# A change to a kernel

A Trainium2 kernel in Tile for eight cores. Each change is traced through the code before it is run; then its result is given, and at the end why.

## The inputs

From the reference program:

~~~python
D_MODEL = 1024
BATCH = 1
SEQ = 256
DEPTH = 1
N_META = 16
CONV_CH = D_MODEL
CONV_WIDTH = 31
RET_HEADS = 4
RET_DK = 256
RET_DV = 512
RET_CHUNK = 128
ROPE_BASE = 10000.0
COLS_CONV = 2 * CONV_CH
COLS_Q = RET_HEADS * RET_DK
COLS_K = RET_HEADS * RET_DK
COLS_V = RET_HEADS * RET_DV
COLS_G = RET_HEADS * RET_DV
COLS_GATE = 2 * D_MODEL
PROJ_COLS = COLS_CONV + COLS_Q + COLS_K + COLS_V + COLS_G + COLS_GATE
N_EXPERTS = 32
TOP_K = 4
D_EXPERT = D_MODEL
SWIGLU_LIMIT = 7.0
SWIGLU_ALPHA = 1.702
EXPERT_BLOCK = 128
EPS = 1e-5
kernel_name = "hybrid_conv_retention_moe_block"
_drawn_inputs = setup_float32
def setup_float32(seed: int = 0) -> dict:
    key = jax.random.key(0)
    ks = jax.random.split(key, 24)
    f32 = jnp.float32
    nrm = lambda k, shape, scale: jax.random.normal(k, shape, f32) * scale
    gain = lambda k, shape: 1.0 + 0.02 * jax.random.normal(k, shape, f32)
    return {
        "x": jax.random.normal(ks[0], (BATCH, SEQ, D_MODEL), f32),
        "meta_tokens": nrm(ks[1], (N_META, D_MODEL), 1.0),
        "norm_mix_w": gain(ks[2], (DEPTH, D_MODEL)),
        "w_in": nrm(ks[3], (DEPTH, D_MODEL, PROJ_COLS), D_MODEL ** -0.5),
        "conv_dw_w": nrm(ks[4], (DEPTH, CONV_WIDTH, CONV_CH), CONV_WIDTH ** -0.5),
        "conv_dw_b": nrm(ks[5], (DEPTH, CONV_CH), 0.02),
        "conv_ln_w": gain(ks[6], (DEPTH, CONV_CH)),
        "conv_ln_b": nrm(ks[7], (DEPTH, CONV_CH), 0.02),
        "w_conv_out": nrm(ks[8], (DEPTH, CONV_CH, D_MODEL), CONV_CH ** -0.5),
        "b_conv_out": nrm(ks[9], (DEPTH, D_MODEL), 0.02),
        "ret_gn_w": gain(ks[10], (DEPTH, RET_HEADS * RET_DV)),
        "w_ret_out": nrm(ks[11], (DEPTH, RET_HEADS * RET_DV, D_MODEL), (RET_HEADS * RET_DV) ** -0.5),
        "w_mix_out": nrm(ks[12], (DEPTH, D_MODEL, D_MODEL), D_MODEL ** -0.5),
        "norm_ffn_w": gain(ks[13], (DEPTH, D_MODEL)),
        "w_router": nrm(ks[14], (DEPTH, D_MODEL, N_EXPERTS), D_MODEL ** -0.5),
        "b_router": nrm(ks[15], (DEPTH, N_EXPERTS), 0.01),
        "w_gate_up": nrm(ks[16], (DEPTH, N_EXPERTS, D_MODEL, 2 * D_EXPERT), D_MODEL ** -0.5),
        "b_gate_up": nrm(ks[17], (DEPTH, N_EXPERTS, 2 * D_EXPERT), 0.02),
        "w_down": nrm(ks[18], (DEPTH, N_EXPERTS, D_EXPERT, D_MODEL), D_EXPERT ** -0.5),
        "b_down": nrm(ks[19], (DEPTH, N_EXPERTS, D_MODEL), 0.02),
        "norm_final_w": gain(ks[20], (D_MODEL,)),
    }
def setup_float32(seed=0):
    import zlib
    import numpy as np
    out = dict(_drawn_inputs(seed))
    spreads = {}
    factors = {'b_gate_up': 5.497, 'b_down': 6.367, 'norm_final_w': 2.958}
    for name, (base, spread) in spreads.items():
        noise = np.random.default_rng([zlib.crc32(name.encode()), seed]).standard_normal(out[name].shape)
        drawn = base * np.exp(spread * noise) if base else spread * noise
        out[name] = __import__('jax').numpy.asarray(drawn.astype(out[name].dtype))
    for name, factor in factors.items():
        out[name] = (out[name] * factor).astype(out[name].dtype)
    return out
def setup_inputs():
    return {k: jnp.asarray(v).astype(jnp.bfloat16) for k, v in setup_float32(0).items()}
~~~

## The kernel

This version passes the check below. Parts that the changes do not touch are left out, as marked.

~~~python
import numpy as np
import concourse.bass as bass
from concourse import mybir
BF = mybir.dt.bfloat16
F16 = mybir.dt.float16
F32 = mybir.dt.float32
ALU = mybir.AluOpType
ACTF = mybir.ActivationFunctionType
ALL = ("core_a", "core_b", "hbm")
GROUPS = [list(range(8))]
EPS = 1e-5
CAP = 64
RING_A = 23
RING_B = 10
DEPTH = 4
def input_shard_spec():
    return {
        "conv_dw_w": (None, None, ALL),
        "conv_dw_b": (None, ALL),
        "conv_ln_w": (None, ALL),
        "conv_ln_b": (None, ALL),
        "w_conv_out": (None, None, ALL),
# ... lines 23 to 42 left out
    pack = np.concatenate([tri, zed, same, iota, selc.reshape(128, 256)], axis=1).astype(np.float16)
    inv = 10000.0 ** (-np.arange(0, 256, 2, dtype=np.float64) / 256)
    ang = inv[:, None] * np.arange(272, dtype=np.float64)[None, :]
    rot = np.concatenate([np.cos(ang), np.sin(ang)], axis=1).astype(np.float16)
# ... lines 47 to 55 left out
    selr = np.zeros((4, 16, 2, 128), np.float32)
# ... lines 57 to 59 left out
    selr = selr.reshape(64, 256).astype(np.float16)
    return ident.astype(np.float16), pack, rot, decay, selr
def kernel(tc, ins, outs):
    nc = tc.nc
    V, S, G, T = nc.vector, nc.scalar, nc.gpsimd, nc.tensor
# ... lines 65 to 69 left out
    c_rot = nc.inline_tensor(rot_np, name="c_rot_tab")
    c_dec = nc.inline_tensor(decay_np, name="c_dec_tab")
    c_selr = nc.inline_tensor(selr_np, name="c_selr_tab")
    pid = nc.sync.partition_id()
# ... lines 74 to 81 left out
    ):
        def bank(dtype=F32, shape=None):
            return pp.tile(shape or [128, 512], dtype, name="b", tag="b")
        p_recv = keep.tile([128, 2, 1024], F16, name="p_recv")
        x_mine = keep.tile([128, 256], F16, name="x_mine")
        x_all = keep.tile([128, 2, 1024], F16, name="x_all")
        g_mine = keep.tile([32, 32], F32, name="g_mine")
        g_all = keep.tile([128, 2, 32], F32, name="g_all")
        q_recv = keep.tile([128, 2, 1024], F16, name="q_recv")
        o_mine = keep.tile([128, 256], BF, name="o_mine")
        o_all = keep.tile([128, 2, 1024], BF, name="o_all")
        h1 = keep.tile([128, 256], F32, name="h1")
        ident16 = keep.tile([128, 128], F16, name="ident16")
        pack = keep.tile([128, 816], F16, name="pack")
        tri16 = pack[:, 0:128]
        zed = pack[:, 128:368]
        same16 = pack[:, 368:496]
# ... lines 99 to 101 left out
        mx = mix_pool.__enter__()
        x_sb = mx.tile([128, 2, 1024], BF, name="x_sb")
        m_sb = mx.tile([16, 1024], BF, name="m_sb")
        diag = mx.tile([128, 31, 128], BF, name="diag")
        rot = mx.tile([128, 2, 272], F16, name="rot")
        hnT = mx.tile([128, 8, 272], F16, name="hnT")
        dec = mx.tile([128, 3, 256], F16, name="dec")
        kT = mx.tile([128, 2, 272], F16, name="kT")
        qT = mx.tile([128, 2, 256], F16, name="qT")
        str_send = mx.tile([2, 512], BF, name="str_send")
        str_recv = mx.tile([16, 2, 256], BF, name="str_recv")
        stc_send = mx.tile([2, 512], BF, name="stc_send")
        stc_recv = mx.tile([16, 2, 256], BF, name="stc_recv")
        yg_mine = mx.tile([128, 512], F16, name="yg_mine")
        yg_all = mx.tile([128, 8, 512], F16, name="yg_all")
        u_mine = mx.tile([128, 256], F16, name="u_mine")
        u_all = mx.tile([128, 8, 256], F16, name="u_all")
        p_send = mx.tile([128, 2, 1024], F16, name="p_send")
        throttled = []
        def load(out, in_):
            d = nc.sync.dma_start(out=out, in_=in_)
            if len(throttled) >= DEPTH:
                tc.add_manual_dep(d.ins, throttled[-DEPTH].ins.name, sync_dep, reason="pace the loads")
            throttled.append(d)
            return d
        chunks = [0]
        def chunk():
            n = chunks[0]
            chunks[0] += 1
            if n < RING_A + 8 or (n - RING_A - 8) % (RING_A + RING_B) >= RING_B:
                return ring.tile([128, 2048], BF, name="wc", tag="wc")
            return ring2.tile([128, 2048], BF, name="wd", tag="wd")
        def load_cols(first):
            c = chunk()
            cv = c[:].rearrange("p (k n) -> p k n", k=8)
            for h in range(2):
                load(cv[:, 4 * h:4 * h + 4, :], w_in[:, 4 * h:4 * h + 4, bass.ds(first, 256)])
            return cv
        def load_cols2(first, second):
            c = chunk()
            cv = c[:].rearrange("p (k n) -> p k n", k=8)
            load(cv[:, :, 0:128], w_in[:, :, bass.ds(first, 128)])
            load(cv[:, :, 128:256], w_in[:, :, bass.ds(second, 128)])
            return cv
# ... lines 146 to 164 left out
        ) as cc:
            S.dma_start(out=ident16[:], in_=c_id[:, :])
            S.preload_act_table(ACTF.Tanh)
# ... lines 168 to 171 left out
            vec = mx.tile([43, 128], BF, name="vec")
            vec2 = mx.tile([64, 128], BF, name="vec2")
            G.dma_start(out=vec[35:43, :], in_=ins["norm_mix_w"][0].rearrange("(t p) -> t p", p=128))
# ... lines 175 to 179 left out
            gnb = mx.tile([128, 2], BF, name="gnb")
            wk_c = load_cols(3072 + head * 256)
            wq_c = load_cols(2048 + head * 256)
            load(rot[:].rearrange("p a b -> p (a b)"), c_rot[:, :])
            wv_c = load_cols(4096 + pid * 256)
            load(dec[:].rearrange("p j i -> p (j i)"), c_dec[bass.ds(head * 128, 128), :])
            wab_c = load_cols2(pid * 128, 1024 + pid * 128)
            load(pack[:], c_pack[:, :])
            selr = mx.tile([16, 2, 128], F16, name="selr")
# ... lines 189 to 201 left out
            x_own = keep.tile([128, 256], BF, name="x_own")
# ... lines 203 to 205 left out
            wffn = keep.tile([128, 256], BF, name="wffn")
            wfin = keep.tile([128, 256], BF, name="wfin")
            wr_bf = mx.tile([128, 8, 32], BF, name="wr_bf")
            br = mx.tile([32, 32], BF, name="br")
            bd = keep.tile([128, 512], BF, name="bd")
            def late_loads():
                G.dma_start(out=gnb[:], in_=ins["ret_gn_w"][0].rearrange("(p t) -> p t", t=2))
                G.dma_start(out=vec2[:], in_=ins["b_gate_up"][0].rearrange("e (t p) -> (e t) p", p=128))
                for dst, src in ((wffn, ins["norm_ffn_w"][0]), (wfin, ins["norm_final_w"])):
                    for j in range(2):
                        G.dma_start(out=dst[64 * j:64 * j + 64, :],
                                    in_=src.rearrange("(q f) -> q f", q=4).unsqueeze(1).to_broadcast([4, 16, 256]))
                G.dma_start(out=wr_bf[:], in_=ins["w_router"][0].rearrange("(k p) e -> p k e", p=128))
                G.dma_start(out=br[:], in_=ins["b_router"][:, :].to_broadcast([32, 32]))
                G.dma_start(out=bd[0:4, :], in_=ins["b_down"][0, :, 0:512])
                G.dma_start(out=bd[64:68, :], in_=ins["b_down"][0, :, 512:1024])
            ordered = tc.manual_schedule(engines={mybir.EngineType.PE, mybir.EngineType.Activation, mybir.EngineType.DVE, mybir.EngineType.Pool})
            ordered.__enter__()
            ones16 = keep.tile([128, 128], F16, name="ones16")
            V.memset(ones16[:], 1.0)
            onec = mx.tile([128, 2, 2], F16, name="onec")
# ... lines 227 to 229 left out
            mhalf = keep.tile([128, 1], F32, name="mhalf")
            V.memset(mhalf[:], -0.5)
            identb = mx.tile([128, 128], BF, name="identb")
# ... lines 233 to 236 left out
            up = mx.tile([128, 286], F16, name="up")
            V.memset(up[:, 0:14], 0.0)
            ss = mx.tile([128, 3], F32, name="ss")
            rs = mx.tile([128, 3], F32, name="rs")
            vt = keep.tile([128, 43], F32, name="vt")
            bgu = keep.tile([128, 64], F32, name="bgu")
            srcs = [(x_sb[:, 0, :], 128, 16), (x_sb[:, 1, :], 128, 144), (m_sb[:], 16, 0)]
            for t, (src, n, off) in enumerate(srcs):
# ... lines 245 to 250 left out
            vps = bank(BF, [128, 1024])
            T.transpose(vps[:, 0:43], vec[:], identb[0:43, 0:43])
            V.tensor_copy(out=vt[:], in_=vps[:, 0:43])
            dwb, lnw, lnb, bco = (vt[:, 31 + i:32 + i] for i in range(4))
            nmw = vt[:, 35:43]
            for t, (src, n, off) in enumerate(srcs):
                xn = mx.tile([128, 1024], F16, name="xn", tag="xn", bufs=3)
                V.tensor_scalar(xn[0:n, :], src, rs[0:n, t:t + 1], None, ALU.mult)
                tp = bank(F16, [128, 1024])
                tpv = tp[:, 0:8 * n].rearrange("p (k t) -> p k t", k=8)
                for k in range(8):
                    T.transpose(tpv[:, k, :], xn[0:n, 128 * k:128 * k + 128], ident16[0:n, 0:n])
                kv = 5 if n == 128 else 8
                V.tensor_tensor(hnT[:, 0:kv, off:off + n], tpv[:, 0:kv, :],
                                nmw[:, 0:kv].unsqueeze(2).to_broadcast([128, kv, n]), ALU.mult)
                for k in range(kv, 8):
                    S.activation(hnT[:, k, off:off + n], tpv[:, k, :], ACTF.Copy, scale=nmw[:, k:k + 1])
            for lo in range(0, 31, 4):
                hi = min(lo + 4, 31)
                G.tensor_tensor(
# ... lines 271 to 276 left out
            def proj(out, wcv, cols, t0, t1):
                for k in range(8):
                    T.matmul(out, lhsT=wcv[:, k, cols], rhs=hnT[:, k, t0:t1], start=k == 0, stop=k == 7)
            lo_c, hi_c = slice(0, 128), slice(128, 256)
            ev_c, od_c = slice(0, 256, 2), slice(1, 256, 2)
            def rotary(dst, z1, z2, t0, n):
                tmp = [mx.tile([128, 272], F32, name=f"rt{i}", tag="rtmp", bufs=4) for i in range(4)]
                c, s = rot[:, 0, t0:t0 + n], rot[:, 1, t0:t0 + n]
                V.tensor_tensor(tmp[0][:, 0:n], z1, c, ALU.mult)
                V.tensor_tensor(tmp[1][:, 0:n], z2, s, ALU.mult)
                G.tensor_tensor(dst[:, 0, 0:n], tmp[0][:, 0:n], tmp[1][:, 0:n], ALU.subtract)
                V.tensor_tensor(tmp[2][:, 0:n], z2, c, ALU.mult)
                V.tensor_tensor(tmp[3][:, 0:n], z1, s, ALU.mult)
                V.tensor_tensor(dst[:, 1, 0:n], tmp[2][:, 0:n], tmp[3][:, 0:n], ALU.add)
            zk1, zk2 = bank(), bank()
            proj(zk1[:, 0:272], wk_c, lo_c, 0, 272)
            proj(zk2[:, 0:272], wk_c, hi_c, 0, 272)
            rotary(kT, zk1[:, 0:272], zk2[:, 0:272], 0, 272)
            zq = bank()
            proj(zq[:, 0:256], wq_c, lo_c, 16, 272)
            proj(zq[:, 256:512], wq_c, hi_c, 16, 272)
            rotary(qT, zq[:, 0:256], zq[:, 256:512], 16, 256)
            vT = mx.tile([128, 3, 256], F16, name="vT")
            vp, vp2 = bank(), bank()
            for o, t0, n in ((vp[:, 0:256], 16, 128), (vp[:, 256:512], 144, 128), (vp2[0:16, 0:256], 0, 16)):
                for k in range(8):
                    T.matmul(o, lhsT=hnT[:, k, t0:t0 + n], rhs=wv_c[:, k, :], start=k == 0, stop=k == 7)
            S.activation(vT[:, 0:2, :], vp[:].rearrange("p (t n) -> p t n", t=2), ACTF.Copy)
            S.activation(vT[0:16, 2, :], vp2[0:16, 0:256], ACTF.Copy)
            za, zb = bank(), bank()
            proj(zb[:, 0:272], wab_c, hi_c, 0, 272)
            proj(za[:, 0:272], wab_c, lo_c, 0, 272)
            tb_ = mx.tile([128, 272], F32, name="tb_")
            S.activation(tb_[:], zb[:, 0:272], ACTF.Tanh, scale=0.5)
            V.scalar_tensor_tensor(up[:, 14:286], tb_[:], 1.0, za[:, 0:272], ALU.add, ALU.mult)
            sT = mx.tile([128, 3, 256], F16, name="sT")
            sp1, sp2 = bank(), bank()
            for o, t0, n in ((sp1[:, 0:256], 16, 128), (sp1[:, 256:512], 144, 128), (sp2[0:16, 0:256], 0, 16)):
                for d in range(2):
                    T.matmul(o, lhsT=kT[:, d, t0:t0 + n], rhs=qT[:, d, :], start=d == 0, stop=d == 1)
            V.scalar_tensor_tensor(
                sT[:, 0:2, :].rearrange("p t n -> p (t n)"), sp1[:], 1.0 / 16,
                dec[:, 0:2, :].rearrange("p t n -> p (t n)"), ALU.mult, ALU.mult,
            )
            V.scalar_tensor_tensor(sT[0:16, 2, :], sp2[0:16, 0:256], 1.0 / 16, dec[0:16, 2, :], ALU.mult, ALU.mult)
            yp = bank()
            for m in range(2):
                o = yp[:, 256 * m:256 * m + 256]
                for t, n in ((0, 128), (1, 128), (2, 16)):
                    T.matmul(o, lhsT=vT[0:n, t, m:256:2], rhs=sT[0:n, t, :], start=t == 0, stop=t == 2)
            y32 = mx.tile([128, 512], F32, name="y32")
            ysq = mx.tile([128, 512], BF, name="ysq")
            y16 = mx.tile([128, 512], BF, name="y16")
            S.activation(ysq[:], yp[:], ACTF.Square)
            V.tensor_copy(out=y16[:], in_=yp[:])
            S.activation(y32[:], yp[:], ACTF.Copy)
            def stats(parts, send, recv, sem):
                stp = bank()
                for i, (s, r) in enumerate(parts):
                    T.matmul(stp[0:2, 0:256], lhsT=onec[:, s, :], rhs=r, start=i == 0, stop=i == len(parts) - 1)
                V.tensor_copy(out=send[:, 0:256], in_=stp[0:2, 0:256])
                V.tensor_tensor(send[:, 256:512], stp[0:2, 0:256], send[:, 0:256], ALU.subtract)
                cc.remote_dma_broadcast_einops(recv[:].rearrange("p h n -> p (h n)"), send[:], remote_sem=sem,
                                               repeat="R s f -> S (R s) f")
                cc.wait_inc(sem, 16, acquire=[recv[:]])
            stats([(0, y16[:, 0:256]), (0, y16[:, 256:512]), (1, ysq[:, 0:256]), (1, ysq[:, 256:512])],
                  str_send, str_recv, cc.sems[0])
            cp = bank()
            for i in range(31):
                T.matmul(cp[:, 0:256], lhsT=diag[:, i, :], rhs=up[:, i:i + 256], start=i == 0, stop=i == 30)
            c16t = mx.tile([128, 256], F16, name="c16t")
            csq = mx.tile([128, 256], BF, name="csq")
            S.activation(csq[:], cp[:, 0:256], ACTF.Square, bias=dwb, scale=0.5)
            V.tensor_scalar(c16t[:], cp[:, 0:256], 0.5, dwb, ALU.mult, ALU.add)
            stats([(0, c16t[:]), (1, csq[:])], stc_send, stc_recv, cc.sems[1])
            wr = mx.tile([128, 8, 32], F32, name="wr")
            G.tensor_copy(out=wr[:], in_=wr_bf[:])
            same32 = keep.tile([128, 128], F32, name="same32")
            G.tensor_copy(out=same32[:], in_=same16)
            id32 = mx.tile([128, 128], F32, name="id32")
            G.tensor_copy(out=id32[:], in_=ident16[:])
            vps2 = bank(BF, [128, 1024])
            T.transpose(vps2[:, 0:64], vec2[:], identb[0:64, 0:64])
            S.activation(bgu[:], vps2[:, 0:64], ACTF.Copy)
            zg = bank()
            proj(zg[:, 0:256], wg_c, ev_c, 16, 272)
            proj(zg[:, 256:512], wg_c, od_c, 16, 272)
            tg = mx.tile([128, 512], F32, name="tg")
            S.activation(tg[:], zg[:], ACTF.Tanh, scale=0.5)
            sg = mx.tile([128, 512], F32, name="sg")
            V.scalar_tensor_tensor(sg[:], tg[:], 1.0, zg[:], ALU.add, ALU.mult)
            zt = bank()
            proj(zt[:, 0:256], wgt_c, lo_c, 16, 272)
            proj(zt[:, 256:512], wgt_c, hi_c, 16, 272)
            tgt = mx.tile([128, 512], F32, name="tgt")
            S.activation(tgt[:], zt[:], ACTF.Tanh, scale=0.5)
            S.preload_act_table_set("natural_log_exp_and_others")
            def norm_stats(recv, selm):
                bp = bank()
                for s in range(2):
                    for hl in range(2):
                        T.matmul(bp[:, 256 * s:256 * s + 256], lhsT=selm[:, s, :], rhs=recv[:, hl, :], start=hl == 0, stop=hl == 1)
                msq = mx.tile([128, 256], F32, name="msq", tag="msq", bufs=2)
                S.activation(msq[:], bp[:, 0:256], ACTF.Square)
                var = mx.tile([128, 256], F32, name="var", tag="var", bufs=2)
                V.scalar_tensor_tensor(var[:], bp[:, 256:512], EPS, msq[:], ALU.add, ALU.subtract)
                S.activation(var[:], var[:], ACTF.Ln)
                rstd = mx.tile([128, 256], F32, name="rstd", tag="rstd", bufs=2)
                S.activation(rstd[:], var[:], ACTF.Exp, scale=-0.5)
                return bp, rstd
            gn05 = mx.tile([128, 2], F32, name="gn05")
            V.tensor_scalar(gn05[:], gnb[:], 0.5, None, ALU.mult)
            bp, rstd = norm_stats(str_recv, selr)
            yn = mx.tile([128, 2, 256], F32, name="yn")
            V.tensor_tensor(yn[:], y32[:].rearrange("p (t n) -> p t n", t=2),
                            bp[:, 0:256].unsqueeze(1).to_broadcast([128, 2, 256]), ALU.subtract)
            for m in range(2):
                V.scalar_tensor_tensor(sg[:, 256 * m:256 * m + 256], sg[:, 256 * m:256 * m + 256],
                                       gn05[:, m:m + 1], yn[:, m, :], ALU.mult, ALU.mult)
            V.tensor_tensor(yg_mine[:].rearrange("p (t n) -> p t n", t=2), sg[:].rearrange("p (t n) -> p t n", t=2),
                            rstd[:].unsqueeze(1).to_broadcast([128, 2, 256]), ALU.mult)
            cc.remote_dma_broadcast_einops(yg_all[:], yg_mine[:], remote_sem=cc.sems[2], repeat="R p f -> S p R f")
            cc.wait_inc(cc.sems[2], 16, acquire=[yg_all[:]])
            bp, rstd = norm_stats(stc_recv, selc)
            cn = mx.tile([128, 256], F32, name="cn")
            V.tensor_tensor(cn[:], c16t[:], bp[:, 0:256], ALU.subtract)
            V.tensor_tensor(cn[:], cn[:], rstd[:], ALU.mult)
            cl = mx.tile([128, 256], F32, name="cl")
            V.tensor_scalar(cl[:], cn[:], lnw, lnb, ALU.mult, ALU.add)
            ce = mx.tile([128, 256], F32, name="ce")
            V.tensor_scalar(ce[:], cl[:], -40.0, None, ALU.max)
            S.activation(ce[:], ce[:], ACTF.Exp, scale=-1.0)
            S.activation(ce[:], ce[:], ACTF.Ln, bias=1.0)
            S.activation(ce[:], ce[:], ACTF.Exp, scale=-1.0)
# ... lines 411 to 413 left out
            bo, bo2 = bank(), bank()
            for r in range(16):
                T.matmul(bo[:, 0:256], lhsT=wro[:, r // 2, r % 2, :],
                         rhs=yg_all[:, r // 2, 256 * (r % 2):256 * (r % 2) + 256], start=r == 0, stop=r == 15)
            m2 = mx.tile([128, 256], F32, name="m2")
            V.scalar_tensor_tensor(m2[:], tgt[:, 256:512], 1.0, bo[:, 0:256], ALU.add, ALU.mult)
            for r in range(8):
                T.matmul(bo2[:, 0:256], lhsT=wco[:, r, :], rhs=u_all[:, r, :], start=r == 0, stop=r == 7)
            m1 = mx.tile([128, 256], F32, name="m1")
            mg = mx.tile([128, 256], F16, name="mg")
            V.tensor_scalar(tgt[:, 0:256], tgt[:, 0:256], 1.0, None, ALU.add)
            V.scalar_tensor_tensor(m1[:], bo2[:, 0:256], bco, tgt[:, 0:256], ALU.add, ALU.mult)
            V.tensor_tensor(mg[:], m1[:], m2[:], ALU.add)
            for j in range(2):
                for f in range(2):
                    o = bank()
                    T.matmul(o[:], lhsT=mg[:, 128 * j:128 * j + 128], rhs=wmx[:, 512 * f:512 * f + 512], start=True, stop=True)
                    if f:
                        S.activation(p_send[:, j, 512 * f:512 * f + 512], o[:], ACTF.Copy, scale=0.5)
                    else:
                        V.tensor_scalar(p_send[:, j, 512 * f:512 * f + 512], o[:], 0.5, None, ALU.mult)
            cc.remote_dma_broadcast_einops(p_recv[:], p_send[:], remote_sem=cc.sems[4], rearrange="R (S i) j f -> S (R i) j f")
            cc.wait_inc(cc.sems[4], 16, acquire=[p_recv[:]])
            def reduce_rows(recv):
                o = bank()
                rf = recv[:].rearrange("p j f -> p (j f)")
                for c in range(8):
                    T.matmul(o[:, 0:256], lhsT=zed[:, 112 - 16 * c:240 - 16 * c], rhs=rf[:, 256 * c:256 * c + 256], start=c == 0, stop=c == 7)
                return o
            def inv_rms(pool, h):
                jk = pool.tile([128, 256], F16, name="jk")
                sq = pool.tile([128, 3], F32, name="sq")
                S.activation(jk[:], h, ACTF.Square, accum_out=sq[:, 0:1])
                o2 = bank()
                T.matmul(o2[:, 0:1], lhsT=same32[:], rhs=sq[:, 0:1], start=True, stop=True)
                V.tensor_scalar(sq[:, 1:2], o2[:, 0:1], 1.0 / 1024, EPS, ALU.mult, ALU.add)
                G.tensor_tensor(sq[:, 2:3], sq[:, 1:2], mhalf[:], ALU.pow)
                return sq[:, 2:3]
            o = reduce_rows(p_recv)
            V.tensor_tensor(h1[:], o[:, 0:256], x_own[:], ALU.add)
            r2 = inv_rms(mx, h1[:])
            hn2 = mx.tile([128, 256], F32, name="hn2")
# ... lines 456 to 463 left out
            h2T = mx.tile([128, 2, 4, 32], F32, name="h2T")
# ... lines 465 to 470 left out
            lo = mx.tile([32, 32], F32, name="lo")
            V.tensor_tensor(lo[:], lp[0:32, 0:32], br[:], ALU.add)
            t8 = mx.tile([32, 8], F32, name="t8")
            V.max(t8[:], lo[:])
            nm = mx.tile([32, 1], F32, name="nm")
            V.tensor_scalar(nm[:], t8[:, 0:1], -1.0, None, ALU.mult)
            ex = mx.tile([32, 32], F32, name="ex")
            S.activation(ex[:], lo[:], ACTF.Exp, bias=nm[:])
            V.memset(t8[:, 4:8], 3.0e38)
            lr = mx.tile([32, 32], F32, name="lr")
            V.match_replace(lr[:], t8[:], lo[:], -3.0e38)
            em = mx.tile([32, 32], F32, name="em")
            es = mx.tile([32, 2], F32, name="es")
# ... lines 484 to 494 left out
            ):
                experts = [load_expert(e) for e in range(4)]
                g4 = mo.tile([128, 2, 4], F32, name="g4")
                V.tensor_copy(out=g4[:], in_=g_all[:, :, bass.ds(pid_v * 4, 4)])
                mk = mo.tile([128, 2, 4], F16, name="mk")
# ... lines 500 to 504 left out
                posm = mo.tile([128, 2, 4], F32, name="posm")
                V.scalar_tensor_tensor(posm[:].rearrange("p j e -> p (j e)"), pos[:, 0:8], 1.0,
                                       mk[:].rearrange("p j e -> p (j e)"), ALU.add, ALU.mult)
                oh = mo.tile([128, 2, 4, CAP], F16, name="oh")
# ... lines 509 to 511 left out
                xg = mo.tile([128, 8, 4 * CAP], F16, name="xg")
# ... lines 513 to 524 left out
                ohg = mo.tile([128, 2, 4, 2, CAP], F16, name="ohg")
# ... lines 526 to 529 left out
                gt = mo.tile([128, 4, 2, 128], F16, name="gt")
                g4h = mo.tile([128, 2, 128], F16, name="g4h")
# ... lines 532 to 534 left out
                gb = mo.tile([128, 2, 128], F16, name="gb")
                def combine_weights():
                    gps = bank(F16, [128, 1024])
                    for e in range(4):
                        for j in range(2):
                            T.transpose(gps[:, 128 * (2 * e + j):128 * (2 * e + j) + 128],
                                        ohg[:, j, e, :, :].rearrange("p d s -> p (d s)"), ident16[:])
                    S.activation(gt[:].rearrange("p e j t -> p (e j t)"), gps[:], ACTF.Copy, scale=0.5)
                    bps = bank(F16, [128, 1024])
                    for j in range(2):
                        T.transpose(bps[:, 128 * j:128 * j + 128], g4h[:, j, :], ident16[:])
                    S.activation(gb[:].rearrange("p j t -> p (j t)"), bps[:, 0:256], ACTF.Copy)
                oo = {}
                def combine(e, ysb):
                    for j in range(2):
                        for dh in range(2):
                            r0 = 64 * dh
                            if e == 0:
                                oo[j, dh] = bank()
                                T.matmul(oo[j, dh][:], lhsT=gb[r0:r0 + 4, j, :], rhs=bd[r0:r0 + 4, :], start=True, stop=False)
                        for dh in range(2):
                            r0 = 64 * dh
                            T.matmul(oo[j, dh][:], lhsT=gt[r0:r0 + 64, e, j, :], rhs=ysb[r0:r0 + 64, :], start=False, stop=e == 3)
                pending = []
                for e in range(4):
                    gu, dn = experts[e]
                    act = mo.tile([128, 8, CAP], F16, name="act", tag="act", bufs=2)
# ... lines 562 to 572 left out
                    for hh in range(2):
                        ov = uv_[hh]
                        gb_, ub_ = (bgu[:, 16 * e + 8 * c + 4 * hh:16 * e + 8 * c + 4 * hh + 4].unsqueeze(2).to_broadcast([128, 4, CAP]) for c in range(2))
                        gv = mo.tile([128, 4, CAP], F32, name="gv", tag="gv", bufs=2)
                        uv = mo.tile([128, 4, CAP], F32, name="uv", tag="uv", bufs=2)
                        th = mo.tile([128, 4, CAP], F32, name="th", tag="th", bufs=2)
# ... lines 579 to 590 left out
                    ysb = mo.tile([128, 512], F16, name="ysb", tag="ysb", bufs=4)
# ... lines 592 to 597 left out
                op = mo.tile([128, 2, 1024], F16, name="op")
# ... lines 599 to 604 left out
                h2 = mo.tile([128, 256], F32, name="h2")
# ... lines 606 to 613 left out
~~~

## The check

Each version is built for the chip and then run in the instruction-level simulator with its race detector on. The run must end, and the outputs must be finite and agree with the reference within bounds. A version can fail by a data race, a semaphore race, a deadlock, NaN or inf, wrong values, a read of memory that it has not written, or a refusal by the build. The simulator fills memory that was never written with NaN and refuses most reads of bytes that still belong to an earlier tile. Tile gives a tile its slot at its first write; tiles of one tag take their slots in the order in which the code first writes them, while other ready work may be reordered; a deadlock over slots is found when the kernel is built.

## Change 1, to the kernel above

~~~diff
--- before.py
+++ after.py
@@ -164,26 +164,27 @@
             sems=10,
         ) as cc:
             S.dma_start(out=ident16[:], in_=c_id[:, :])
-            S.preload_act_table(ACTF.Tanh)
+            S.preload_act_table_set("natural_log_exp_and_others")
             xv = ins["x"][0].rearrange("(j p) d -> p j d", p=128)
             load(x_sb[:, 0, :], xv[:, 0, :])
             load(x_sb[:, 1, :], xv[:, 1, :])
             load(m_sb[:], ins["meta_tokens"][:, :])
             vec = mx.tile([43, 128], BF, name="vec")
+            vecn = mx.tile([8, 128], BF, name="vecn")
             vec2 = mx.tile([64, 128], BF, name="vec2")
-            G.dma_start(out=vec[35:43, :], in_=ins["norm_mix_w"][0].rearrange("(t p) -> t p", p=128))
+            G.dma_start(out=vecn[:], in_=ins["norm_mix_w"][0].rearrange("(t p) -> t p", p=128))
             G.dma_start(out=vec[0:31, :], in_=ins["conv_dw_w"][0])
             G.dma_start(out=vec[31:32, :], in_=ins["conv_dw_b"][:, :])
             G.dma_start(out=vec[32:33, :], in_=ins["conv_ln_w"][:, :])
             G.dma_start(out=vec[33:34, :], in_=ins["conv_ln_b"][:, :])
             G.dma_start(out=vec[34:35, :], in_=ins["b_conv_out"][:, :])
             gnb = mx.tile([128, 2], BF, name="gnb")
+            wab_c = load_cols2(1024 + pid * 128, pid * 128)
             wk_c = load_cols(3072 + head * 256)
+            load(rot[:].rearrange("p a b -> p (a b)"), c_rot[:, :])
             wq_c = load_cols(2048 + head * 256)
-            load(rot[:].rearrange("p a b -> p (a b)"), c_rot[:, :])
             wv_c = load_cols(4096 + pid * 256)
             load(dec[:].rearrange("p j i -> p (j i)"), c_dec[bass.ds(head * 128, 128), :])
-            wab_c = load_cols2(pid * 128, 1024 + pid * 128)
             load(pack[:], c_pack[:, :])
             selr = mx.tile([16, 2, 128], F16, name="selr")
             load(selr[:].rearrange("p s m -> p (s m)"), c_selr[bass.ds(head * 16, 16), :])
@@ -236,11 +237,18 @@
                 T.matmul(warm[:, 0:128], lhsT=ones16[:], rhs=ones16[:], start=True, stop=True)
             up = mx.tile([128, 286], F16, name="up")
             V.memset(up[:, 0:14], 0.0)
+            def fill(n):
+                f = bank()
+                for _ in range(n):
+                    T.matmul(f[:, 0:368], lhsT=ones16[:], rhs=pack[:, 0:368], start=True, stop=True)
             ss = mx.tile([128, 3], F32, name="ss")
             rs = mx.tile([128, 3], F32, name="rs")
             vt = keep.tile([128, 43], F32, name="vt")
             bgu = keep.tile([128, 64], F32, name="bgu")
+            nmw = keep.tile([128, 8], F32, name="nmw")
+            dwb, lnw, lnb, bco = (vt[:, 31 + i:32 + i] for i in range(4))
             srcs = [(x_sb[:, 0, :], 128, 16), (x_sb[:, 1, :], 128, 144), (m_sb[:], 16, 0)]
+            xns, tps = [], []
             for t, (src, n, off) in enumerate(srcs):
                 if t == 1:
                     V.scalar_tensor_tensor(p_send[0:n, 1, :], src, 1.0, src, ALU.mult, ALU.mult, accum_out=ss[0:n, t:t + 1])
@@ -248,26 +256,42 @@
                     S.activation(p_send[0:n, 0, :], src, ACTF.Square, accum_out=ss[0:n, t:t + 1])
                 V.tensor_scalar(rs[0:n, t:t + 1], ss[0:n, t:t + 1], 1.0 / 1024, EPS, ALU.mult, ALU.add)
                 G.tensor_tensor(rs[0:n, t:t + 1], rs[0:n, t:t + 1], mhalf[0:n, 0:1], ALU.pow)
-            vps = bank(BF, [128, 1024])
-            T.transpose(vps[:, 0:43], vec[:], identb[0:43, 0:43])
-            V.tensor_copy(out=vt[:], in_=vps[:, 0:43])
-            dwb, lnw, lnb, bco = (vt[:, 31 + i:32 + i] for i in range(4))
-            nmw = vt[:, 35:43]
-            for t, (src, n, off) in enumerate(srcs):
+            def scale(t):
+                src, n, off = srcs[t]
                 xn = mx.tile([128, 1024], F16, name="xn", tag="xn", bufs=3)
                 V.tensor_scalar(xn[0:n, :], src, rs[0:n, t:t + 1], None, ALU.mult)
+                xns.append(xn)
+            def flip(t):
+                src, n, off = srcs[t]
                 tp = bank(F16, [128, 1024])
                 tpv = tp[:, 0:8 * n].rearrange("p (k t) -> p k t", k=8)
                 for k in range(8):
-                    T.transpose(tpv[:, k, :], xn[0:n, 128 * k:128 * k + 128], ident16[0:n, 0:n])
-                kv = 5 if n == 128 else 8
-                V.tensor_tensor(hnT[:, 0:kv, off:off + n], tpv[:, 0:kv, :],
+                    T.transpose(tpv[:, k, :], xns[t][0:n, 128 * k:128 * k + 128], ident16[0:n, 0:n])
+                tps.append(tpv)
+            def evac(t, kv):
+                src, n, off = srcs[t]
+                V.tensor_tensor(hnT[:, 0:kv, off:off + n], tps[t][:, 0:kv, :],
                                 nmw[:, 0:kv].unsqueeze(2).to_broadcast([128, kv, n]), ALU.mult)
                 for k in range(kv, 8):
-                    S.activation(hnT[:, k, off:off + n], tpv[:, k, :], ACTF.Copy, scale=nmw[:, k:k + 1])
+                    S.activation(hnT[:, k, off:off + n], tps[t][:, k, :], ACTF.Copy, scale=nmw[:, k:k + 1])
+            vps = bank(BF, [128, 1024])
+            T.transpose(vps[:, 0:8], vecn[:], identb[0:8, 0:8])
+            V.tensor_copy(out=nmw[:], in_=vps[:, 0:8])
+            scale(0)
+            flip(0)
+            scale(1)
+            flip(1)
+            evac(0, 5)
+            vps1 = bank(BF, [128, 1024])
+            T.transpose(vps1[:, 0:43], vec[:], identb[0:43, 0:43])
+            S.activation(vt[:], vps1[:, 0:43], ACTF.Copy)
+            scale(2)
+            flip(2)
+            evac(1, 5)
+            evac(2, 8)
             for lo in range(0, 31, 4):
                 hi = min(lo + 4, 31)
-                G.tensor_tensor(
+                (G if lo < 24 else V).tensor_tensor(
                     diag[:, lo:hi, :],
                     identb[:].unsqueeze(1).to_broadcast([128, hi - lo, 128]),
                     vt[:, lo:hi].unsqueeze(2).to_broadcast([128, hi - lo, 128]),
@@ -284,52 +308,14 @@
                 c, s = rot[:, 0, t0:t0 + n], rot[:, 1, t0:t0 + n]
                 V.tensor_tensor(tmp[0][:, 0:n], z1, c, ALU.mult)
                 V.tensor_tensor(tmp[1][:, 0:n], z2, s, ALU.mult)
-                G.tensor_tensor(dst[:, 0, 0:n], tmp[0][:, 0:n], tmp[1][:, 0:n], ALU.subtract)
                 V.tensor_tensor(tmp[2][:, 0:n], z2, c, ALU.mult)
                 V.tensor_tensor(tmp[3][:, 0:n], z1, s, ALU.mult)
+                V.tensor_tensor(dst[:, 0, 0:n], tmp[0][:, 0:n], tmp[1][:, 0:n], ALU.subtract)
                 V.tensor_tensor(dst[:, 1, 0:n], tmp[2][:, 0:n], tmp[3][:, 0:n], ALU.add)
-            zk1, zk2 = bank(), bank()
-            proj(zk1[:, 0:272], wk_c, lo_c, 0, 272)
-            proj(zk2[:, 0:272], wk_c, hi_c, 0, 272)
-            rotary(kT, zk1[:, 0:272], zk2[:, 0:272], 0, 272)
-            zq = bank()
-            proj(zq[:, 0:256], wq_c, lo_c, 16, 272)
-            proj(zq[:, 256:512], wq_c, hi_c, 16, 272)
-            rotary(qT, zq[:, 0:256], zq[:, 256:512], 16, 256)
-            vT = mx.tile([128, 3, 256], F16, name="vT")
-            vp, vp2 = bank(), bank()
-            for o, t0, n in ((vp[:, 0:256], 16, 128), (vp[:, 256:512], 144, 128), (vp2[0:16, 0:256], 0, 16)):
-                for k in range(8):
-                    T.matmul(o, lhsT=hnT[:, k, t0:t0 + n], rhs=wv_c[:, k, :], start=k == 0, stop=k == 7)
-            S.activation(vT[:, 0:2, :], vp[:].rearrange("p (t n) -> p t n", t=2), ACTF.Copy)
-            S.activation(vT[0:16, 2, :], vp2[0:16, 0:256], ACTF.Copy)
-            za, zb = bank(), bank()
-            proj(zb[:, 0:272], wab_c, hi_c, 0, 272)
-            proj(za[:, 0:272], wab_c, lo_c, 0, 272)
-            tb_ = mx.tile([128, 272], F32, name="tb_")
-            S.activation(tb_[:], zb[:, 0:272], ACTF.Tanh, scale=0.5)
-            V.scalar_tensor_tensor(up[:, 14:286], tb_[:], 1.0, za[:, 0:272], ALU.add, ALU.mult)
-            sT = mx.tile([128, 3, 256], F16, name="sT")
-            sp1, sp2 = bank(), bank()
-            for o, t0, n in ((sp1[:, 0:256], 16, 128), (sp1[:, 256:512], 144, 128), (sp2[0:16, 0:256], 0, 16)):
-                for d in range(2):
-                    T.matmul(o, lhsT=kT[:, d, t0:t0 + n], rhs=qT[:, d, :], start=d == 0, stop=d == 1)
-            V.scalar_tensor_tensor(
-                sT[:, 0:2, :].rearrange("p t n -> p (t n)"), sp1[:], 1.0 / 16,
-                dec[:, 0:2, :].rearrange("p t n -> p (t n)"), ALU.mult, ALU.mult,
-            )
-            V.scalar_tensor_tensor(sT[0:16, 2, :], sp2[0:16, 0:256], 1.0 / 16, dec[0:16, 2, :], ALU.mult, ALU.mult)
-            yp = bank()
-            for m in range(2):
-                o = yp[:, 256 * m:256 * m + 256]
-                for t, n in ((0, 128), (1, 128), (2, 16)):
-                    T.matmul(o, lhsT=vT[0:n, t, m:256:2], rhs=sT[0:n, t, :], start=t == 0, stop=t == 2)
-            y32 = mx.tile([128, 512], F32, name="y32")
-            ysq = mx.tile([128, 512], BF, name="ysq")
-            y16 = mx.tile([128, 512], BF, name="y16")
-            S.activation(ysq[:], yp[:], ACTF.Square)
-            V.tensor_copy(out=y16[:], in_=yp[:])
-            S.activation(y32[:], yp[:], ACTF.Copy)
+            def sigmoid(buf):
+                S.activation(buf, buf, ACTF.Exp, scale=-1.0)
+                S.activation(buf, buf, ACTF.Ln, bias=1.0)
+                S.activation(buf, buf, ACTF.Exp, scale=-1.0)
             def stats(parts, send, recv, sem):
                 stp = bank()
                 for i, (s, r) in enumerate(parts):
@@ -339,38 +325,6 @@
                 cc.remote_dma_broadcast_einops(recv[:].rearrange("p h n -> p (h n)"), send[:], remote_sem=sem,
                                                repeat="R s f -> S (R s) f")
                 cc.wait_inc(sem, 16, acquire=[recv[:]])
-            stats([(0, y16[:, 0:256]), (0, y16[:, 256:512]), (1, ysq[:, 0:256]), (1, ysq[:, 256:512])],
-                  str_send, str_recv, cc.sems[0])
-            cp = bank()
-            for i in range(31):
-                T.matmul(cp[:, 0:256], lhsT=diag[:, i, :], rhs=up[:, i:i + 256], start=i == 0, stop=i == 30)
-            c16t = mx.tile([128, 256], F16, name="c16t")
-            csq = mx.tile([128, 256], BF, name="csq")
-            S.activation(csq[:], cp[:, 0:256], ACTF.Square, bias=dwb, scale=0.5)
-            V.tensor_scalar(c16t[:], cp[:, 0:256], 0.5, dwb, ALU.mult, ALU.add)
-            stats([(0, c16t[:]), (1, csq[:])], stc_send, stc_recv, cc.sems[1])
-            wr = mx.tile([128, 8, 32], F32, name="wr")
-            G.tensor_copy(out=wr[:], in_=wr_bf[:])
-            same32 = keep.tile([128, 128], F32, name="same32")
-            G.tensor_copy(out=same32[:], in_=same16)
-            id32 = mx.tile([128, 128], F32, name="id32")
-            G.tensor_copy(out=id32[:], in_=ident16[:])
-            vps2 = bank(BF, [128, 1024])
-            T.transpose(vps2[:, 0:64], vec2[:], identb[0:64, 0:64])
-            S.activation(bgu[:], vps2[:, 0:64], ACTF.Copy)
-            zg = bank()
-            proj(zg[:, 0:256], wg_c, ev_c, 16, 272)
-            proj(zg[:, 256:512], wg_c, od_c, 16, 272)
-            tg = mx.tile([128, 512], F32, name="tg")
-            S.activation(tg[:], zg[:], ACTF.Tanh, scale=0.5)
-            sg = mx.tile([128, 512], F32, name="sg")
-            V.scalar_tensor_tensor(sg[:], tg[:], 1.0, zg[:], ALU.add, ALU.mult)
-            zt = bank()
-            proj(zt[:, 0:256], wgt_c, lo_c, 16, 272)
-            proj(zt[:, 256:512], wgt_c, hi_c, 16, 272)
-            tgt = mx.tile([128, 512], F32, name="tgt")
-            S.activation(tgt[:], zt[:], ACTF.Tanh, scale=0.5)
-            S.preload_act_table_set("natural_log_exp_and_others")
             def norm_stats(recv, selm):
                 bp = bank()
                 for s in range(2):
@@ -384,54 +338,126 @@
                 rstd = mx.tile([128, 256], F32, name="rstd", tag="rstd", bufs=2)
                 S.activation(rstd[:], var[:], ACTF.Exp, scale=-0.5)
                 return bp, rstd
-            gn05 = mx.tile([128, 2], F32, name="gn05")
-            V.tensor_scalar(gn05[:], gnb[:], 0.5, None, ALU.mult)
-            bp, rstd = norm_stats(str_recv, selr)
-            yn = mx.tile([128, 2, 256], F32, name="yn")
-            V.tensor_tensor(yn[:], y32[:].rearrange("p (t n) -> p t n", t=2),
-                            bp[:, 0:256].unsqueeze(1).to_broadcast([128, 2, 256]), ALU.subtract)
+            za, zb = bank(), bank()
+            proj(zb[:, 0:272], wab_c, lo_c, 0, 272)
+            proj(za[:, 0:272], wab_c, hi_c, 0, 272)
+            sb_ = mx.tile([128, 272], F32, name="sb_")
+            V.tensor_scalar(sb_[:], zb[:, 0:272], -40.0, None, ALU.max)
+            sigmoid(sb_[:])
+            V.tensor_tensor(up[:, 14:286], sb_[:], za[:, 0:272], ALU.mult)
+            zk1, zk2 = bank(), bank()
+            proj(zk1[:, 0:272], wk_c, lo_c, 0, 272)
+            proj(zk2[:, 0:272], wk_c, hi_c, 0, 272)
+            rotary(kT, zk1[:, 0:272], zk2[:, 0:272], 0, 272)
+            cp = bank()
+            for i in range(31):
+                T.matmul(cp[:, 0:256], lhsT=diag[:, i, :], rhs=up[:, i:i + 256], start=i == 0, stop=i == 30)
+            c16t = mx.tile([128, 256], F16, name="c16t")
+            csq = mx.tile([128, 256], BF, name="csq")
+            V.tensor_scalar(c16t[:], cp[:, 0:256], dwb, None, ALU.add)
+            S.activation(csq[:], c16t[:], ACTF.Square)
+            zq = bank()
+            proj(zq[:, 0:256], wq_c, lo_c, 16, 272)
+            proj(zq[:, 256:512], wq_c, hi_c, 16, 272)
+            stats([(0, c16t[:]), (1, csq[:])], stc_send, stc_recv, cc.sems[1])
+            rotary(qT, zq[:, 0:256], zq[:, 256:512], 16, 256)
+            vT = mx.tile([128, 3, 256], F16, name="vT")
+            vp, vp2 = bank(), bank()
+            for o, t0, n in ((vp[:, 0:256], 16, 128), (vp[:, 256:512], 144, 128), (vp2[0:16, 0:256], 0, 16)):
+                for k in range(8):
+                    T.matmul(o, lhsT=hnT[:, k, t0:t0 + n], rhs=wv_c[:, k, :], start=k == 0, stop=k == 7)
+            S.activation(vT[:, 0:2, :], vp[:].rearrange("p (t n) -> p t n", t=2), ACTF.Copy)
+            S.activation(vT[0:16, 2, :], vp2[0:16, 0:256], ACTF.Copy)
+            sT = mx.tile([128, 3, 256], F16, name="sT")
+            sp1, sp2 = bank(), bank()
+            for o, t0, n in ((sp1[:, 0:256], 16, 128), (sp1[:, 256:512], 144, 128), (sp2[0:16, 0:256], 0, 16)):
+                for d in range(2):
+                    T.matmul(o, lhsT=kT[:, d, t0:t0 + n], rhs=qT[:, d, :], start=d == 0, stop=d == 1)
+            V.scalar_tensor_tensor(
+                sT[:, 0:2, :].rearrange("p t n -> p (t n)"), sp1[:], 1.0 / 16,
+                dec[:, 0:2, :].rearrange("p t n -> p (t n)"), ALU.mult, ALU.mult,
+            )
+            V.scalar_tensor_tensor(sT[0:16, 2, :], sp2[0:16, 0:256], 1.0 / 16, dec[0:16, 2, :], ALU.mult, ALU.mult)
+            zg = bank()
+            proj(zg[:, 0:256], wg_c, ev_c, 16, 272)
+            proj(zg[:, 256:512], wg_c, od_c, 16, 272)
+            y16 = mx.tile([128, 512], F16, name="y16")
+            ysq = mx.tile([128, 512], BF, name="ysq")
+            yps = [bank(), bank()]
             for m in range(2):
-                V.scalar_tensor_tensor(sg[:, 256 * m:256 * m + 256], sg[:, 256 * m:256 * m + 256],
-                                       gn05[:, m:m + 1], yn[:, m, :], ALU.mult, ALU.mult)
-            V.tensor_tensor(yg_mine[:].rearrange("p (t n) -> p t n", t=2), sg[:].rearrange("p (t n) -> p t n", t=2),
-                            rstd[:].unsqueeze(1).to_broadcast([128, 2, 256]), ALU.mult)
-            cc.remote_dma_broadcast_einops(yg_all[:], yg_mine[:], remote_sem=cc.sems[2], repeat="R p f -> S p R f")
-            cc.wait_inc(cc.sems[2], 16, acquire=[yg_all[:]])
+                for t, n in ((0, 128), (1, 128), (2, 16)):
+                    T.matmul(yps[m][:, 0:256], lhsT=vT[0:n, t, m:256:2], rhs=sT[0:n, t, :], start=t == 0, stop=t == 2)
+                h = slice(256 * m, 256 * m + 256)
+                V.tensor_copy(out=y16[:, h], in_=yps[m][:, 0:256])
+                S.activation(ysq[:, h], y16[:, h], ACTF.Square)
+            vps2 = bank(BF, [128, 1024])
+            T.transpose(vps2[:, 0:64], vec2[:], identb[0:64, 0:64])
+            zt = bank()
+            proj(zt[:, 0:256], wgt_c, lo_c, 16, 272)
+            stats([(0, y16[:, 0:256]), (0, y16[:, 256:512]), (1, ysq[:, 0:256]), (1, ysq[:, 256:512])],
+                  str_send, str_recv, cc.sems[0])
+            proj(zt[:, 256:512], wgt_c, hi_c, 16, 272)
+            sg = mx.tile([128, 512], F32, name="sg")
+            V.tensor_scalar(sg[:], zg[:], -40.0, None, ALU.max)
             bp, rstd = norm_stats(stc_recv, selc)
             cn = mx.tile([128, 256], F32, name="cn")
             V.tensor_tensor(cn[:], c16t[:], bp[:, 0:256], ALU.subtract)
             V.tensor_tensor(cn[:], cn[:], rstd[:], ALU.mult)
+            sigmoid(sg[:])
             cl = mx.tile([128, 256], F32, name="cl")
             V.tensor_scalar(cl[:], cn[:], lnw, lnb, ALU.mult, ALU.add)
             ce = mx.tile([128, 256], F32, name="ce")
             V.tensor_scalar(ce[:], cl[:], -40.0, None, ALU.max)
-            S.activation(ce[:], ce[:], ACTF.Exp, scale=-1.0)
-            S.activation(ce[:], ce[:], ACTF.Ln, bias=1.0)
-            S.activation(ce[:], ce[:], ACTF.Exp, scale=-1.0)
+            sigmoid(ce[:])
+            gn = mx.tile([128, 2], F32, name="gn")
+            V.tensor_copy(out=gn[:], in_=gnb[:])
+            for m in range(2):
+                h = slice(256 * m, 256 * m + 256)
+                V.scalar_tensor_tensor(sg[:, h], sg[:, h], gn[:, m:m + 1], zg[:, h], ALU.mult, ALU.mult)
             V.tensor_tensor(u_mine[:], ce[:], cl[:], ALU.mult)
             cc.remote_dma_broadcast_einops(u_all[:], u_mine[:], remote_sem=cc.sems[3], repeat="R p f -> S p R f")
             cc.wait_inc(cc.sems[3], 16, acquire=[u_all[:]])
+            tgt = mx.tile([128, 512], F32, name="tgt")
+            bp, rstd = norm_stats(str_recv, selr)
+            yn = mx.tile([128, 2, 256], F32, name="yn")
+            V.tensor_tensor(yn[:], y16[:].rearrange("p (t n) -> p t n", t=2),
+                            bp[:, 0:256].unsqueeze(1).to_broadcast([128, 2, 256]), ALU.subtract)
+            V.tensor_tensor(yn[:].rearrange("p t n -> p (t n)"), yn[:].rearrange("p t n -> p (t n)"), sg[:], ALU.mult)
+            V.tensor_tensor(yg_mine[:].rearrange("p (t n) -> p t n", t=2), yn[:],
+                            rstd[:].unsqueeze(1).to_broadcast([128, 2, 256]), ALU.mult)
+            cc.remote_dma_broadcast_einops(yg_all[:], yg_mine[:], remote_sem=cc.sems[2], repeat="R p f -> S p R f")
+            cc.wait_inc(cc.sems[2], 16, acquire=[yg_all[:]])
+            V.tensor_scalar(tgt[:], zt[:], -40.0, None, ALU.max)
+            sigmoid(tgt[:])
+            S.activation(bgu[:], vps2[:, 0:64], ACTF.Copy)
+            wr = mx.tile([128, 8, 32], F32, name="wr")
+            G.tensor_copy(out=wr[:], in_=wr_bf[:])
+            same32 = keep.tile([128, 128], F32, name="same32")
+            G.tensor_copy(out=same32[:], in_=same16)
+            id32 = mx.tile([128, 128], F32, name="id32")
+            G.tensor_copy(out=id32[:], in_=ident16[:])
             bo, bo2 = bank(), bank()
+            fill(10)
+            for r in range(8):
+                T.matmul(bo2[:, 0:256], lhsT=wco[:, r, :], rhs=u_all[:, r, :], start=r == 0, stop=r == 7)
+            fill(10)
             for r in range(16):
                 T.matmul(bo[:, 0:256], lhsT=wro[:, r // 2, r % 2, :],
                          rhs=yg_all[:, r // 2, 256 * (r % 2):256 * (r % 2) + 256], start=r == 0, stop=r == 15)
+            m1 = mx.tile([128, 256], F32, name="m1")
+            V.scalar_tensor_tensor(m1[:], bo2[:, 0:256], bco, tgt[:, 0:256], ALU.add, ALU.mult)
             m2 = mx.tile([128, 256], F32, name="m2")
-            V.scalar_tensor_tensor(m2[:], tgt[:, 256:512], 1.0, bo[:, 0:256], ALU.add, ALU.mult)
-            for r in range(8):
-                T.matmul(bo2[:, 0:256], lhsT=wco[:, r, :], rhs=u_all[:, r, :], start=r == 0, stop=r == 7)
-            m1 = mx.tile([128, 256], F32, name="m1")
+            V.tensor_tensor(m2[:], tgt[:, 256:512], bo[:, 0:256], ALU.mult)
             mg = mx.tile([128, 256], F16, name="mg")
-            V.tensor_scalar(tgt[:, 0:256], tgt[:, 0:256], 1.0, None, ALU.add)
-            V.scalar_tensor_tensor(m1[:], bo2[:, 0:256], bco, tgt[:, 0:256], ALU.add, ALU.mult)
             V.tensor_tensor(mg[:], m1[:], m2[:], ALU.add)
             for j in range(2):
                 for f in range(2):
                     o = bank()
                     T.matmul(o[:], lhsT=mg[:, 128 * j:128 * j + 128], rhs=wmx[:, 512 * f:512 * f + 512], start=True, stop=True)
                     if f:
-                        S.activation(p_send[:, j, 512 * f:512 * f + 512], o[:], ACTF.Copy, scale=0.5)
+                        S.activation(p_send[:, j, 512 * f:512 * f + 512], o[:], ACTF.Copy)
                     else:
-                        V.tensor_scalar(p_send[:, j, 512 * f:512 * f + 512], o[:], 0.5, None, ALU.mult)
+                        V.tensor_copy(out=p_send[:, j, 512 * f:512 * f + 512], in_=o[:])
             cc.remote_dma_broadcast_einops(p_recv[:], p_send[:], remote_sem=cc.sems[4], rearrange="R (S i) j f -> S (R i) j f")
             cc.wait_inc(cc.sems[4], 16, acquire=[p_recv[:]])
             def reduce_rows(recv):
@@ -449,6 +475,7 @@
                 V.tensor_scalar(sq[:, 1:2], o2[:, 0:1], 1.0 / 1024, EPS, ALU.mult, ALU.add)
                 G.tensor_tensor(sq[:, 2:3], sq[:, 1:2], mhalf[:], ALU.pow)
                 return sq[:, 2:3]
+            fill(14)
             o = reduce_rows(p_recv)
             V.tensor_tensor(h1[:], o[:, 0:256], x_own[:], ALU.add)
             r2 = inv_rms(mx, h1[:])
~~~

### Trace

1. Hunks in order.
   - The activation preload becomes `natural_log_exp_and_others`. `vecn` [8,128] is added and takes the `norm_mix_w` DMA. `wab_c` loads first with swapped halves, and `rot` moves before `wq_c`.
   - `fill` (one bank each call), `nmw` [128,8], `xns` and `tps` are added.
   - The norm loop becomes `scale`, `flip`, `evac`. `vps` has 8 columns and `vps1` has 43. The last diagonals go to `V`.
   - In `rotary`, the subtract moves from Pool to `V`. The projections, convolution and retention blocks move down, and `sigmoid` replaces Tanh.
   - `stats` for the convolution (`sems[1]`) now precedes retention (`sems[0]`); `u` (`sems[3]`) precedes `yg` (`sems[2]`).
   - The gates lose their 0.5 factors, and three `fill` calls are added.

2. Activation set. Does each ScalarE function used after the preload exist in the set? `sigmoid` uses Exp and Ln, which the Trainium skill's ScalarE page puts together in that set. Copy is listed there as filler for every set. Square already ran after this same set in the earlier `norm_stats`. A load is also placed by the compiler before an activation that needs one. Nothing fails here.

3. The split weight-vector tile. `vec = mx.tile([43, 128], BF, name="vec")` keeps 43 rows. Its writers are now `vec[0:31, :]`, `vec[31:32, :]`, `vec[32:33, :]`, `vec[33:34, :]` and `vec[34:35, :]`. Their union is rows 0 to 34. The former writer of rows 35 to 42 was `vec[35:43, :]`, and that DMA now reads `out=vecn[:]`. The eight rows are 8 × 128 × 2 bytes under the name `vec`, with no writer in the printed code.

4. Is the unwritten part read? `T.transpose(vps1[:, 0:43], vec[:], identb[0:43, 0:43])` takes all 43 rows as input and a 43-row identity. Row 0 is read from the convolution weights, row 20 likewise, row 34 from `b_conv_out`, and row 42 from bytes that nothing wrote. The narrower reader, `vps[:, 0:8]` from `vecn[:]`, is complete, since eight rows are written and eight read. Only the 43-row reader overreaches.

5. Could an omitted line write rows 35 to 42? The hunk prints the whole stretch from `vec` to `gnb`, and no memset of `vec` stands there. The lines left out around `onec` and `identb` are not visible, and no guess is made about them; the passing version needed no such write, because all 43 rows came by DMA. The printed writers leave the gap.

6. What the read brings. The bytes hold the simulator's NaN fill unless they belong to an older tile, and either way they are not this tile's data. The product against the identity puts them in `vps1` columns 35 to 42, and any multiply by zero would spread NaN to the other columns. `S.activation(vt[:], vps1[:, 0:43], ACTF.Copy)` then reads all 43. Later users take `vt[:, lo:hi]` up to 31 and columns 31 to 34, so columns 35 to 42 have no consumer. That spares the later arithmetic only if the transpose is a pure move; the read in step 4 happens in any case, on every core.

7. Swapped halves of `wab_c`. `load_cols2(1024 + pid * 128, pid * 128)` puts the gate in columns 0 to 127. `proj(zb..., lo_c)` takes the gate and `proj(za..., hi_c)` the value, so the swap is matched.

8. Scaling. Earlier, `up` was (tanh(b/2)+1)·a, twice the sigmoid product, and the convolution output took 0.5. Now `up` is sigmoid·a and `c16t` adds `dwb` with no factor. `sg` held twice zg·sigmoid with `gn05`; it now holds the plain product with `gn`. `tgt` is now plain sigmoid and the 0.5 on `p_send` is gone. With input limited at −40, exp(40) is about 2.4e17, finite in F32. The values agree.

9. PSUM slots. The `bufs` of tag `b` is in an omitted line; the PSUM has eight banks per the Trainium skill, so eight is the most it can be. First writes in code order: `warm`, `vps`, `tp` 0, `tp` 1, `vps1`, `tp` 2, `zb`, `za`, `zk1`, `zk2`, `cp`, `zq`, `stp`, `vp`, `vp2`, `sp1`, `sp2`, `zg`, two `yps`, `vps2`, `zt`, `stp`, two `bp`. Can a long-lived bank block? At the first `fill`, `zg` is the one eight back; its last reader is the `sg` product, which is ahead of the `yg` broadcast and needs the `zg` sums, `gn` and the `sg` sigmoid. `bo` lands eight after `vps2`, whose reader `S.activation(bgu[:]...)` waits for `zt`, already computed on TensorE. The order gives no cycle at eight slots.

10. Exchanges. Does reordering let one increment serve another wait? `stc` has `sems[1]`, `str` has `sems[0]`, `u` has `sems[3]`, `yg` has `sems[2]`; each `wait_inc(sem, 16, ...)` has its own semaphore, and every core runs the same order. The `p_send` scratch use before `evac` is unchanged in kind. `yg_mine` is built from `y16`, `sg` and `rstd`, all written before.

11. `fill` reads `ones16` and `pack[:, 0:368]`, within 816 columns, and `load(pack[:], ...)` writes it. The results are never read. The `rotary` subtract on `V` has both inputs in SBUF starting at partition 0, so no quadrant mismatch arises.

12. Weighing. The moves, scale changes and semaphore changes close. The one open fault is certain and early: `T.transpose` of `vec[:]` reads rows 35 to 42, which no printed line writes after the DMA went to `vecn`. It can be reported as the unwritten read itself, or as the NaN it delivers; the read comes first. The forecast is a failure by reading memory never written.

Verdict before the run: it reads memory that it has not written, or goes out of bounds (chance of passing: 6 in 100).

### Result

The version produced NaN or inf.

~~~text
concourse.bass_interp.WorkerFailure: Worker process crashed during simulation: 1 (exit code 1), 2 (exit code 1), 3 (exit code 1), 4 (exit code 1), 5 (exit code 1), 6 (exit code 1), 7 (exit code 1), 8 (exit code 1)
Worker 1 raised bass_rust.NonfiniteError: b_321 has 1024 nan elements, 18.6046511627907%
(The other workers' errors are in this exception's `raised`, and on stderr.)
~~~

## Trying a fix

Steps 3, 4 and 6 found it: 1024 NaN of 18.6046511627907% means 5504 elements, so 8 × 128 of 43 × 128, in `b_321`, a bank and so `vps1`. A repair cuts `vec`, its transpose, its copy and `vt` to the 35 rows still written.

~~~diff
--- before.py
+++ after.py
@@ -170,5 +170,5 @@
             load(x_sb[:, 1, :], xv[:, 1, :])
             load(m_sb[:], ins["meta_tokens"][:, :])
-            vec = mx.tile([43, 128], BF, name="vec")
+            vec = mx.tile([35, 128], BF, name="vec")
             vecn = mx.tile([8, 128], BF, name="vecn")
             vec2 = mx.tile([64, 128], BF, name="vec2")
@@ -244,5 +244,5 @@
             ss = mx.tile([128, 3], F32, name="ss")
             rs = mx.tile([128, 3], F32, name="rs")
-            vt = keep.tile([128, 43], F32, name="vt")
+            vt = keep.tile([128, 35], F32, name="vt")
             bgu = keep.tile([128, 64], F32, name="bgu")
             nmw = keep.tile([128, 8], F32, name="nmw")
@@ -284,6 +284,6 @@
             evac(0, 5)
             vps1 = bank(BF, [128, 1024])
-            T.transpose(vps1[:, 0:43], vec[:], identb[0:43, 0:43])
-            S.activation(vt[:], vps1[:, 0:43], ACTF.Copy)
+            T.transpose(vps1[:, 0:35], vec[:], identb[0:35, 0:35])
+            S.activation(vt[:], vps1[:, 0:35], ACTF.Copy)
             scale(2)
             flip(2)
~~~

All 35 rows of `vec` come from its five DMAs, and the printed users of `vt` stop at column 34. The count stays odd, as 43 was, so a paired last slot falls on unread column 35. No tile grows. The run stopped early, so a later fault in the reordered exchanges, the bank order or the new scaling could still show, though the recount at eight banks finds none. A pass is likely. Chance of passing: 87 in 100.

The patched version passed the check.

The pass confirms that the 35 rows with a DMA cover every read of `vec`, and that the new order, banks and scaling hold in the simulator; the patched version was not run on a chip. The patch cures the fault: it removes the unwritten rows from the read, adds no ordering and gives up no part of the change. The printed code shows no other place to mend.

## Why change 1 failed

The deciding rule is the check's: memory never written holds NaN, and NaN that a transpose moves into a bank fails the version when the next instruction reads it there. Before the change, `G.dma_start(out=vec[35:43, :]` wrote the rows that the transpose reads last. On a chip the eight rows would hold leftover data, and no printed line uses columns 35 to 42 of `vt`, into which that data is copied; whether a leftover NaN could reach the other columns there, the runs do not show.

The trace in hindsight. The cause was right, though the reported event differs from the forecast. Steps 3 and 4 decided it.

Step 12 is false in "The forecast is a failure by reading memory never written": the run reported a `NonfiniteError` on the bank, and the read itself was not refused.

Step 6 left open whether NaN would spread "to the other columns". The count settles it for the simulator: 8 of 43 columns, so the transpose was a pure move. Step 5 left open whether a left-out line wrote the rows, and the result supports its reading. Step 9 assumed eight banks, because the line that sets the count is left out; the patched version's pass shows no deadlock at its actual setting.

To carry over. When a DMA is redirected from part of a packed tile to a new tile, add up the rows still written and compare them with every read of the old one, such as `vec[:]` in a transpose.
